# A change to a kernel

A Trainium2 kernel in raw Bass. Each change is traced through the code before it is run; then its result is given, and at the end why.

## The inputs

From the reference program:

~~~python
D_MODEL = 1024
BATCH = 1
SEQ = 512
DEPTH = 2
N_HEADS = 4
HEAD_DIM = D_MODEL // N_HEADS
BLOCK = 128
D_FF = 2816
N_EXPERTS = 8
TOP_K = 2
D_FF_EXPERT = D_FF // 4
PLE_DIM = 256
N_A = DEPTH // 2
N_B = DEPTH - N_A
N_DENSE = (DEPTH + 1) // 2
N_MOE = DEPTH // 2
DEEPNORM_ALPHA = (2.0 * DEPTH) ** 0.25
DEEPNORM_BETA = (8.0 * DEPTH) ** -0.25
FORGET_BIAS_INIT = 2.0
LN_EPS = 1e-5
kernel_name = "yoco_stickbreak_fox_moe_deepnorm"
_drawn_inputs = setup_inputs
def setup_inputs(seed: int = 0) -> dict:
    key = jax.random.key(seed)
    ks = jax.random.split(key, 20)
    d = D_MODEL
    f32 = jnp.float32
    sd = d ** -0.5
    beta = DEEPNORM_BETA
    nrm = lambda k, shape: jax.random.normal(k, shape, f32)
    x = nrm(ks[0], (BATCH, SEQ, d))
    p = nrm(ks[1], (DEPTH, BATCH, SEQ, PLE_DIM))
    qkv_col_scale = jnp.concatenate([jnp.ones((2 * d,), f32), jnp.full((d,), beta, f32)])
    a_w_qkv = nrm(ks[2], (N_A, d, 3 * d)) * sd * qkv_col_scale
    a_w_o = nrm(ks[3], (N_A, d, d)) * sd * beta
    kvf_col_scale = jnp.concatenate([jnp.ones((d,), f32), jnp.full((d,), beta, f32),
                                     jnp.ones((N_HEADS,), f32)])
    kvf_w = nrm(ks[4], (d, 2 * d + N_HEADS)) * sd * kvf_col_scale
    kvf_b_f = FORGET_BIAS_INIT + 0.1 * nrm(ks[5], (N_HEADS,))
    b_w_q = nrm(ks[6], (N_B, d, d)) * sd
    b_w_o = nrm(ks[7], (N_B, d, d)) * sd * beta
    ffn_w_gu = nrm(ks[8], (N_DENSE, d, 2 * D_FF)) * sd
    ffn_w_down = nrm(ks[9], (N_DENSE, D_FF, d)) * (D_FF ** -0.5) * beta
    moe_w_router = nrm(ks[10], (N_MOE, d, N_EXPERTS)) * sd
    moe_w_gu = nrm(ks[11], (N_MOE, N_EXPERTS, d, 2 * D_FF_EXPERT)) * sd
    moe_w_down = nrm(ks[12], (N_MOE, N_EXPERTS, D_FF_EXPERT, d)) * (D_FF_EXPERT ** -0.5) * beta
    ple_w_proj = nrm(ks[13], (DEPTH, PLE_DIM, d)) * (PLE_DIM ** -0.5) * beta
    ple_w_gate = nrm(ks[14], (DEPTH, d, d)) * sd
    ln_g = 1.0 + 0.02 * nrm(ks[15], (DEPTH, 2, d))
    ln_b = 0.02 * nrm(ks[16], (DEPTH, 2, d))
    return {"x": x, "p": p, "a_w_qkv": a_w_qkv, "a_w_o": a_w_o,
            "kvf_w": kvf_w, "kvf_b_f": kvf_b_f, "b_w_q": b_w_q, "b_w_o": b_w_o,
            "ffn_w_gu": ffn_w_gu, "ffn_w_down": ffn_w_down,
            "moe_w_router": moe_w_router, "moe_w_gu": moe_w_gu, "moe_w_down": moe_w_down,
            "ple_w_proj": ple_w_proj, "ple_w_gate": ple_w_gate,
            "ln_g": ln_g, "ln_b": ln_b}
def setup_inputs(seed=0):
    import zlib
    import numpy as np
    out = dict(_drawn_inputs(seed))
    spreads = {}
    factors = {'kvf_b_f': 64.0}
    for name, (base, spread) in spreads.items():
        noise = np.random.default_rng([zlib.crc32(name.encode()), seed]).standard_normal(out[name].shape)
        drawn = base * np.exp(spread * noise) if base else spread * noise
        out[name] = jnp.asarray(drawn.astype(out[name].dtype))
    for name, factor in factors.items():
        out[name] = (out[name] * factor).astype(out[name].dtype)
    return out
~~~

## The kernel

This version passes the check below. Parts that the changes do not touch are left out, as marked.

~~~python
from contextlib import ExitStack
import concourse.bass as bass
from concourse import mybir
F32 = mybir.dt.float32
R32 = mybir.dt.float32r
U32 = mybir.dt.uint32
I32 = mybir.dt.int32
ACT = mybir.ActivationFunctionType
ALU = mybir.AluOpType
AX = mybir.AxisListType
P = 128
SEQ = 512
D = 1024
KD = D // P
TT = SEQ // P
H = 4
DH = D // H
DT = DH // P
FF = 2816
KF = FF // P
NE = 8
FE = 704
FC = (3 * P, FE - 3 * P)
KE = -(-FE // P)
FE_LAST = FE - (KE - 1) * P
PD = 256
KP = PD // P
# ... lines 28 to 32 left out
BIG = 3e38
RAW = 4
SPLIT = 2
DEEP = 4
CH = 1536
WID = [SEQ - n * P for n in range(TT)]
OFF = [sum(WID[:n]) for n in range(TT)]
TRI = sum(WID)
# ... lines 41 to 46 left out
BASE, SIZE, COUNT, NEXT_SIZE = {}, {}, {}, {}
_at = 0
for _n, (_name, _count, _size) in enumerate(PHASES):
    BASE[_name], SIZE[_name], COUNT[_name] = _at, _size, _count
# ... lines 51 to 74 left out
    return 2 + t if half == 0 and n <= 2 else 4 + t
def share(t, n):
    return 1 if t < n - 1 else TT - n + 1
# ... lines 78 to 89 stand in the diff
    if name in EARLY and isinstance(q, int) and RAW * q + j < BASE[name] + 2:
        return [j + 2] if j == 0 else []
    return [j + 1]
def quads(eng, name, step, peel=False):
    first, rounds = BASE[name] // RAW, COUNT[name] // RAW
    start = 1 if name in EARLY else 0
# ... lines 96 to 108 left out
def build(nc, x, p, a_w_qkv, a_w_o, kvf_w, kvf_b_f, b_w_q, b_w_o, ffn_w_gu, ffn_w_down,
          moe_w_router, moe_w_gu, moe_w_down, ple_w_proj, ple_w_gate, ln_g, ln_b, out):
    with ExitStack() as ctx:
        base = (nc.sbuf_base + 63) // 64 * 64
        place = [base]
        def at(name, shape, dt, offset):
            return nc.alloc_sbuf_tensor_at(name, shape, dt, offset=offset)
        def sb(name, shape, dt=F32):
            n = 4
            for s in shape[1:]:
                n *= s
            t = at(name, shape, dt, place[0])
            place[0] += (n + 31) // 32 * 32
            return t
        def sem(name):
            return ctx.enter_context(nc.semaphore(name))
        x_exact = sb("x_exact", [P, KD, SEQ])
        work0 = place[0]
        x_hi = sb("x_hi", [P, KD, SEQ], R32)
        x_lo = sb("x_lo", [P, KD, SEQ], R32)
        raw = [sb(f"raw{i}", [P, CH]) for i in range(RAW)]
        w_hi = [sb(f"w_hi{i}", [P, CH], R32) for i in range(SPLIT)]
        w_lo = [sb(f"w_lo{i}", [P, CH], R32) for i in range(SPLIT)]
        ident = sb("ident", [P, P])
        ones = sb("ones", [P, P])
# ... lines 134 to 137 left out
        cum = sb("cum", [P, P])
        keep = sb("keep", [P, P])
        floor_a = sb("floor_a", [P, P])
        clip_b = sb("clip_b", [P, P])
        ln_rows = sb("ln_rows", [64, P])
        ln_cols = sb("ln_cols", [P, 64])
# ... lines 144 to 159 stand in the diff
        logits = sb("logits", [P, TT, NE])
        top = sb("top", [P, TT, NE])
        top_at = sb("top_at", [P, TT, NE], U32)
# ... lines 163 to 178 left out
        G = (place[0] + 63) // 64 * 64
        KB = 1024
# ... lines 181 to 183 left out
        q_hi = at("q_hi", [P, KD, SEQ], R32, G)
        q_lo = at("q_lo", [P, KD, SEQ], R32, G + 16 * KB)
        k_hi = at("k_hi", [P, KD, SEQ], R32, G + 32 * KB)
        k_lo = at("k_lo", [P, KD, SEQ], R32, G + 48 * KB)
        v_hi = at("v_hi", [P, TT, D], R32, G + 64 * KB)
        v_lo = at("v_lo", [P, TT, D], R32, G + 80 * KB)
# ... lines 190 to 226 left out
        raw_mem = work0 + 32 * KB
# ... lines 228 to 231 left out
        gate_lo = w_lo + [at(f"gate_lo{i}", [P, 2 * 512], R32, raw_mem + 6 * i * KB) for i in range(RAW)]
        wk = lambda name, shape, dt, o: at(name, shape, dt, work0 + o)
        ln_a = wk("ln_a", [P, TRI], F32, 0)
        sp = wk("sp", [P, TRI], F32, 5 * KB)
        sp_hi = wk("sp_hi", [P, TRI], R32, 10 * KB)
        sp_lo = wk("sp_lo", [P, TRI], R32, 15 * KB)
# ... lines 238 to 248 stand in the diff
        x_dram = nc.dram_tensor("x_dram", (SEQ, D), F32, kind="Internal").ap()
        y_dram = nc.dram_tensor("y_dram", (2 * SEQ + P, D), F32, kind="Internal").ap()
        raw_loaded = [sem(f"raw_loaded{i}") for i in range(RAW)]
        last_loaded = [sem(f"last_loaded{i}") for i in range(2)]
        small_loaded = sem("small_loaded")
# ... lines 254 to 260 left out
        chunk_done = sem("chunk_done")
        drained = sem("drained")
# ... lines 263 to 267 left out
        turned = sem("turned")
# ... lines 269 to 298 left out
        mixed = sem("mixed")
        mix_hi = sem("mix_hi")
        mix_lo = sem("mix_lo")
        f_done = sem("f_done")
        f_turned = sem("f_turned")
# ... lines 304 to 315 stand in the diff
        w_turned = sem("w_turned")
        wt_hi_ready = sem("wt_hi_ready")
        wt_ready = sem("wt_ready")
# ... lines 319 to 378 left out
        def _(sp_eng):
# ... lines 380 to 412 left out
            def load_small():
                sp_eng.dma_start(w_f[:, :, :], cols(kvf_w, 2 * D, H)).then_inc(small_loaded, 16)
                sp_eng.dma_start(w_r[:, :, :], cols(moe_w_router[0], 0, NE)).then_inc(small_loaded, 16)
# ... lines 416 to 422 stand in the diff
                    load_q(q, i, j, last)
            quads(sp_eng, "q0", q0_step)
            load_small()
            load_p(0)
            quads(sp_eng, "k0", from_cols(a_w_qkv[0], D))
            quads(sp_eng, "v0", v_step(a_w_qkv[0], 2 * D))
            quads(sp_eng, "o0", from_cols(a_w_o[0], 0))
            quads(sp_eng, "gu", gu_step)
# ... lines 431 to 441 stand in the diff
                if c < RAW:
                    sp_eng.wait_ge(lo_ready, L0 - RAW + c + 1)
                e, c = (e, c - RAW) if c >= RAW else (e - 1, c + 12 - RAW)
# ... lines 445 to 448 left out
            with experts(nc, sp_eng) as e:
                for c in range(8):
                    half, up, kh = c // 4, c // 2 % 2, c % 2
                    col = up * FE + half * FC[0]
                    src = moe_w_gu[0][bass.ds(e, 1), kh * 4 * P:(kh + 1) * 4 * P, col:col + FC[half]]
                    raw_free(e, c)
                    sp_eng.dma_start(flat(c % RAW, 4, FC[half]), src.rearrange("e (k p) n -> p (e k) n", p=P)
                                     ).then_inc(raw_loaded[c % RAW], 16)
                for c in range(4):
                    full, r0, col = (3, 2)[c % 2], c % 2 * 3 * P, c // 2 * 512
                    raw_free(e, 8 + c)
                    src = moe_w_down[0][bass.ds(e, 1), r0:r0 + full * P, col:col + 512]
                    sp_eng.dma_start(flat(c, 3, 512)[:, 0:full, :], src.rearrange("e (k p) n -> p (e k) n", p=P)
                                     ).then_inc(raw_loaded[c], 16)
                    if c % 2:
                        src = moe_w_down[0][bass.ds(e, 1), (KE - 1) * P:FE, col:col + 512]
                        sp_eng.dma_start(raw[c][0:FE_LAST, 1024:1536], src.rearrange("e p n -> (e p) n")
                                         ).then_inc(last_loaded[c // 2], 16)
            def gate1_step(q, i, j, last):
# ... lines 468 to 470 left out
                else:
                    sp_eng.wait_ge(lo_ready, L0 + 8 * NE + max(c - RAW, c - RAW + (c < RAW + 2)))
# ... lines 473 to 480 left out
            for t in range(TT):
                sp_eng.dma_start(y_one[:, t, :], y_dram[t * P:(t + 1) * P, :]).then_inc(y_first_loaded[t], 16)
                sp_eng.dma_start(y_two[:, t, :], y_dram[SEQ + t * P:SEQ + (t + 1) * P, :]).then_inc(y_loaded[t], 16)
            for t in range(TT):
                for h in range(2):
                    f = slice(h * 512, (h + 1) * 512)
                    sp_eng.wait_ge(out_ready, 2 * t + h + 1)
                    sp_eng.dma_start(out.rearrange("b (t p) d -> (b p) t d", p=P)[:, t, f], y_one[:, t, f]).then_inc(out_stored, 16)
            sp_eng.wait_ge(out_stored, 16 * 2 * TT)
# ... lines 490 to 496 stand in the diff
            pool.wait_ge(built, 1)
            cuts = [(ident, ALU.not_equal, 1.0, 1, -1),
                    (neg_incl_f, ALU.is_ge, 0.0, 1, -1),
                    (cum, ALU.is_ge, 0.0, -1, 1),
# ... lines 501 to 503 left out
            for t, op, fill, mult, step in cuts:
                pool.affine_select(out=t[:, :], in_=t[:, :], pattern=[[step, P]], compare_op=op, fill=fill,
                                   base=0, channel_multiplier=mult).then_inc(built, 1)
# ... lines 507 to 570 left out
        def _(pe):
            def mm3(o, s_hi, s_lo, m_hi, m_lo, start, stop):
                pe.matmul(o, s_hi, m_hi, start=start, stop=False, skip_group_check=True)
                pe.matmul(o, s_hi, m_lo, start=False, stop=False, skip_group_check=True)
                return pe.matmul(o, s_lo, m_hi, start=False, stop=stop, skip_group_check=True)
            def weights(q, j):
                pe.wait_ge(lo_ready, 4 * q + j + 1)
# ... lines 578 to 585 left out
                else:
                    pe.wait_ge(lo_ready, others_count(e, c))
# ... lines 588 to 594 stand in the diff
                            return
                        weights(q, 1)
                        free_of(DRAINED[name])
                        if name == "gate0":
                            pe.wait_ge(proj_out, 1)
                        for k in range(KD + LAG):
                            if k < KD:
                                pe.wait_ge(turned_lo if name == "q0" else x_ready, arriving + k + 1)
                            for c, kk in ((0, k), (1, k - LAG)):
                                if 0 <= kk < KD:
                                    w = slice(kk * P, (kk + 1) * P)
                                    mm = mm3(bank[c][:, :], w_hi[c][:, w], w_lo[c][:, w], m_hi[:, kk, :], m_lo[:, kk, :],
                                             kk == 0, kk == KD - 1)
                                    if kk == KD - 1:
                                        mm.then_inc(chunk_done, 1)
                        return
                    weights(q, j)
                    if name == "gate0" and i == 0 and j == 2:
                        pe.wait_ge(proj_out, 2)
                    if not isinstance(i, int) or i or ahead:
                        free_of(DRAINED[name] + 4 * i + j - 3)
                    elif j == 0:
                        free_of(DRAINED[name])
                    for k in range(KD):
                        w = slice(k * P, (k + 1) * P)
# ... lines 620 to 626 stand in the diff
                    if j % 2 == 0:
                        free_of(DRAINED[name] + (0 if i == 0 and j == 0 else 4 * i + j - 2))
                    for t in range(TT):
                        for k in range(4):
                            w, kk = slice(k * 256, (k + 1) * 256), j % 2 * 4 + k
                            mm = mm3(bank[j // 2 * 4 + t][:, 0:256], x_hi[:, kk, t * P:(t + 1) * P],
                                     x_lo[:, kk, t * P:(t + 1) * P], w_hi[j % 2][:, w], w_lo[j % 2][:, w],
                                     kk == 0, kk == KD - 1)
                    mm.then_inc(chunk_done, 1)
                quads(pe, name, step)
            def mean(n, k):
                name, per = (("o0", 1), ("down", 2), ("o1", 1))[n]
                pe.wait_ge(drained, DRAINED[name] + per * (k + 1))
# ... lines 640 to 648 left out
            def turn_p(layer):
                pe.wait_ge(p_loaded, 16 * (layer + 1))
                for k in range(KP):
                    for t in range(TT):
                        mm = pe.transpose(bank[6 + k][:, t * P:(t + 1) * P], p_tok[:, t, k * P:(k + 1) * P], ident[:, :])
                    mm.then_inc(turned, 1)
# ... lines 655 to 686 left out
            tiles("q0", x_hi, x_lo, arriving=0)
            tiles("k0", x_hi, x_lo, ahead=1)
# ... lines 689 to 736 left out
            tiles("gu", x_hi, x_lo, arriving=0)
            def down_step(q, i, j, last):
# ... lines 739 to 741 left out
                for k in range(KF // 2):
                    w, kk = slice(k * P, (k + 1) * P), j % 2 * (KF // 2) + k
                    mm = mm3(bank[j // 2][:, :], w_hi[j % 2][:, w], w_lo[j % 2][:, w], h_hi[:, kk, :], h_lo[:, kk, :],
                             kk == 0, kk == KF - 1)
                mm.then_inc(chunk_done, 1)
            pe.wait_ge(drained, DRAINED["down"])
# ... lines 748 to 753 left out
            tiles("gate0", x_hi, x_lo, arriving=KD)
            tiles("q1", x_hi, x_lo, arriving=2 * KD)
            pe.wait_ge(small_loaded, 48)
            pe.wait_ge(embedded, KD)
# ... lines 758 to 804 stand in the diff
                pe.wait_ge(wt_ready, TT * (h + 1))
                pe.wait_ge(mix_lo, KD + DT * h)
# ... lines 807 to 823 stand in the diff
            for k in range(KD):
                mean(2, k)
# ... lines 826 to 885 left out
            q0 = BASE["moe"] // RAW
            def first_half(t, c, e):
                half, up, kh = c // 4, c // 2 % 2, c % 2
                for k in range(4):
                    w, kk = slice(k * FC[half], (k + 1) * FC[half]), kh * 4 + k
# ... lines 891 to 894 left out
            def second_half(t, c):
                for k in range(3):
                    kk = c % 2 * 3 + k
# ... lines 898 to 983 left out
        def _(act):
            def split_hi(q, j, n, last64=None):
                act.wait_ge(raw_loaded[j], 16 * (q + 1))
                if not isinstance(q, int) or 4 * q + j >= SPLIT:
                    act.wait_ge(chunk_done, 4 * q + j - 1)
                if last64 is None:
                    act.copy(w_hi[j % 2][:, 0:n], raw[j][:, 0:n]).then_inc(hi_ready, 1)
                else:
                    act.wait_ge(last_loaded[j // 2], last64)
                    act.copy(w_hi[j % 2][:, 0:1024], raw[j][:, 0:1024])
                    act.copy(w_hi[j % 2][0:FE_LAST, 1024:1536], raw[j][0:FE_LAST, 1024:1536]).then_inc(hi_ready, 1)
            def second_early(name):
                split_hi(BASE[name] // RAW, 1, SIZE[name])
            def ahead(name, q, j, last):
                n = NEXT_SIZE[name] if last else SIZE[name]
                for c in ahead_of(name, j, q) if n else []:
                    split_hi(q + c // RAW, c % RAW, n)
            def deep_ahead(q, i, j):
                if 4 * i + j + DEEP - 1 < COUNT["gate1"]:
                    c = 4 * q + j + DEEP - 1
# ... lines 1004 to 1015 stand in the diff
                    if j % 2 == 0:
                        return
                    act.wait_ge(chunk_done, 4 * q + j + 1)
                    g = 2 * i + j // 2
                    for t in range(TT):
                        op = act.copy(v_hi[:, t, g * 256:(g + 1) * 256], bank[j // 2 * 4 + t][:, 0:256])
                    op.then_inc(out_hi, 2)
                quads(act, name, step, peel=True)
            def sum_hi(n, k):
                act.wait_ge(summed, KD * n + k + 1)
                act.copy(x_hi[:, k, :], x_exact[:, k, :]).then_inc(y_hi_ready, 1)
# ... lines 1027 to 1034 left out
            def project_out(j):
                act.wait_ge(chunk_done, BASE["proj0"] + j + 1)
# ... lines 1037 to 1100 left out
            tiles_hi("q0", q_hi, SCALE)
            tiles_hi("k0", k_hi)
            values_hi("v0")
            def mix_high(h):
                for d in range(DT):
                    act.wait_ge(mixed, DT * h + d + 1)
                    act.copy(q_hi[:, DT * (h % H) + d, :], bank[6 + d][:, :]).then_inc(mix_hi, 1)
            act.preload_act_table_set("natural_log_exp_and_others")
            act.wait_ge(drained, DRAINED["o0"])
            for h in range(H):
                for g, group in enumerate(((3, 2, 1), (0,))):
                    lo, hi = OFF[group[-1]], OFF[group[0]] + WID[group[0]]
# ... lines 1113 to 1119 left out
                    act.activation(ln_a[:, lo:hi], ln_a[:, lo:hi], ACT.Exp, scale=-1.0).then_inc(exped, 1)
                    act.wait_ge(exped, 2 * h + g + 1)
                    act.activation(ln_a[:, lo:hi], ln_a[:, lo:hi], ACT.Ln, bias=1.0).then_inc(logged, 1)
                for g, (lo, hi) in enumerate(((OFF[1], TRI), (0, OFF[1]))):
                    act.wait_ge(sp_ready, 2 * h + g + 1)
                    act.copy(sp_hi[:, lo:hi], sp[:, lo:hi]).then_inc(sp_hi_ready, 1)
# ... lines 1126 to 1136 left out
            def gu_step(q, i, j, last):
# ... lines 1138 to 1141 left out
                act.wait_ge(chunk_done, 4 * q + j + 1)
                act.activation(h_tmp[j // 2][:, :], bank[j - 1][:, :], ACT.Silu).then_inc(gated, 1)
                act.wait_ge(hidden, m + 1)
                act.copy(h_hi[:, m, :], h_tmp[j // 2][:, :]).then_inc(out_hi, 2)
            quads(act, "gu", gu_step, peel=True)
            residual_hi("down", 1)
            turned_p(0)
# ... lines 1149 to 1188 stand in the diff
                act.wait_ge(rows_turned, t + 1)
                act.copy(x_rows[:, t, 0:512], bank[t % 2 * 2][:, :])
                act.copy(x_rows[:, t, 512:1024], bank[t % 2 * 2 + 1][:, :]).then_inc(rows_copied, 1)
# ... lines 1192 to 1194 left out
            act.activation(g_exp[:, :], g_diff[:, :], ACT.Exp).then_inc(gate_exp, 1)
            turned_p(1)
            quads(act, "proj1", lambda q, i, j, last: ahead("proj1", q, j, last))
            q0 = BASE["moe"] // RAW
# ... lines 1199 to 1273 left out
            def spread(t):
                act.wait_ge(centre_ready, t + 1)
                act.activation(x_back[:, t, :], y_two[:, t, :], ACT.Square, bias=row_stats[:, 1, t:t + 1],
                               accum_out=row_stats[:, 2, t:t + 1]).then_inc(spread_ready, 1)
# ... lines 1278 to 1312 left out
        def _(dve):
            def minus(dst, a, b):
                return dve.tensor_tensor(dst, a, b, ALU.subtract)
            def split_lo(q, j, n, last64=False):
                dve.wait_ge(hi_ready, 4 * q + j + 1)
                if last64:
                    minus(w_lo[j % 2][:, 0:1024], raw[j][:, 0:1024], w_hi[j % 2][:, 0:1024].bitcast(F32))
                    minus(w_lo[j % 2][0:FE_LAST, 1024:1536], raw[j][0:FE_LAST, 1024:1536],
                          w_hi[j % 2][0:FE_LAST, 1024:1536].bitcast(F32)).then_inc(lo_ready, 1)
                else:
                    minus(w_lo[j % 2][:, 0:n], raw[j][:, 0:n], w_hi[j % 2][:, 0:n].bitcast(F32)).then_inc(lo_ready, 1)
            def second_early(name):
                split_lo(BASE[name] // RAW, 1, SIZE[name])
            def ahead(name, q, j, last):
# ... lines 1327 to 1329 left out
            def deep_ahead(q, i, j):
                if 4 * i + j + DEEP - 1 < COUNT["gate1"]:
                    c, n = 4 * q + j + DEEP - 1, SIZE["gate1"]
                    dve.wait_ge(hi_ready, c + 1)
                    minus(w_lo[c % DEEP][:, 0:n], raw[c % RAW][:, 0:n], w_hi[c % DEEP][:, 0:n].bitcast(F32)
                          ).then_inc(lo_ready, 1)
# ... lines 1336 to 1347 stand in the diff
                    if j % 2 == 0:
                        return
                    g = 2 * i + j // 2
                    c = slice(g * 256, (g + 1) * 256)
                    dve.wait_ge(out_hi, OUT_HI[name] + 2 * (g + 1))
                    for t in range(TT):
                        op = low(v_lo[:, t, c], bank[j // 2 * 4 + t][:, 0:256], v_hi[:, t, c])
                    op.then_inc(drained, 2)
                quads(dve, name, step, peel=True)
            def sum_exact(k, psum):
                dve.scalar_tensor_tensor(out=x_exact[:, k, :], in0=x_exact[:, k, :], scalar=ALPHA, in1=psum,
                                         op0=ALU.mult, op1=ALU.add).then_inc(summed, 1)
# ... lines 1360 to 1365 left out
            def residual(name, n):
                def step(q, i, j, last):
                    ahead(name, q, j, last)
                    if name != "down":
                        dve.wait_ge(chunk_done, 4 * q + j + 1)
                        add_residual(n, 4 * i + j, bank[j][:, :]).then_inc(drained, 1)
                    elif j % 2:
                        dve.wait_ge(chunk_done, 4 * q + j + 1)
                        add_residual(n, 2 * i + j // 2, bank[j // 2][:, :]).then_inc(drained, 2)
                quads(dve, name, step, peel=True)
            def norm(n):
# ... lines 1377 to 1389 left out
                def scale(k):
# ... lines 1391 to 1457 left out
            tiles_lo("q0", q_hi, q_lo, SCALE)
            tiles_lo("k0", k_hi, k_lo)
# ... lines 1460 to 1465 left out
            for h in range(H):
                for g, group in enumerate(((3, 2, 1), (0,))):
                    lo, hi = OFF[group[-1]], OFF[group[0]] + WID[group[0]]
# ... lines 1469 to 1484 left out
                for g, n in enumerate(reversed(range(TT))):
                    dve.wait_ge(tail_done, TT * h + g + 1)
                    dve.tensor_tensor(a_diag[:, n, :], bank[n][:, 0:P], floor_a[:, :], ALU.min).then_inc(diag_cut, 1)
                if h:
                    dve.wait_ge(mixed, DT * h)
                for g, (lo, hi) in enumerate(((OFF[1], TRI), (0, OFF[1]))):
                    dve.wait_ge(a_ready, TT * h + (TT - 1, TT)[g])
                    dve.tensor_copy(a_hi[:, lo:hi], ln_a[:, lo:hi]).then_inc(a_hi_ready, 1)
                    dve.wait_ge(a_hi_ready, 2 * h + g + 1)
                    minus(a_lo[:, lo:hi], ln_a[:, lo:hi], a_hi[:, lo:hi].bitcast(F32)).then_inc(a_lo_ready, 1)
# ... lines 1495 to 1497 left out
            def gu_step(q, i, j, last):
# ... lines 1499 to 1503 left out
                dve.tensor_tensor(t[:, :], t[:, :], bank[j][:, :], ALU.mult).then_inc(hidden, 1)
                dve.wait_ge(out_hi, OUT_HI["gu"] + 2 * (m + 1))
                minus(h_lo[:, m, :], t[:, :], h_hi[:, m, :].bitcast(F32)).then_inc(drained, 2)
            quads(dve, "gu", gu_step, peel=True)
            residual("down", 1)
            turned_p(0)
            norm(1)
            gate(0)
# ... lines 1512 to 1571 stand in the diff
            dve.wait_ge(router_done, 1)
            dve.tensor_copy(logits_e[:, :], bank[5][0:NE, :]).then_inc(route_step, 1)
# ... lines 1574 to 1580 left out
            minus(g_diff[:, :], top[:, :, 1], top[:, :, 0]).then_inc(route_step, 1)
# ... lines 1582 to 1592 left out
            dve.tensor_tensor(sel_any[:, :, :], sel[:, 0, :, :], sel[:, 1, :, :], ALU.add).then_inc(route_step, 1)
# ... lines 1594 to 1653 left out
            q0 = BASE["moe"] // RAW
# ... lines 1655 to 1787 left out
~~~

## The check

Each version is built for the chip and then run in the instruction-level simulator with its race detector on. The run must end, and the outputs must be finite and agree with the reference within bounds. A version can fail by a data race, a semaphore race, a deadlock, NaN or inf, wrong values, a read of memory that it has not written, or a refusal by the build. The simulator fills memory that was never written with NaN and refuses most reads of bytes that still belong to an earlier tile. The race detector takes semaphore waits and drains, with what follows from them, as order. Queue order serves between TensorE's matmuls and transposes, except in the row-tile case below; on another engine it does not order a compute instruction's write after an earlier compute instruction's read, whatever the distance. It also counts as data races, when nothing orders them, two engines on one PSUM bank and 32-partition quadrant, reads included; two matmuls from different row tiles of one tiling mode into one bank and quadrant; and two Pool instructions in which different Q7 cores both read or both write the same 16 partitions, the cores being counted from each operand's start partition. A wait on an engine's compute instruction covers its earlier compute instructions. Most reads of SBUF or PSUM bytes last written under another tensor's name are refused, padding included.

## Change 1, to the kernel above

~~~diff
--- before.py
+++ after.py
@@ -78,12 +78,12 @@
 DRAINED, _n = {}, 0
 for _name in ("q0", "k0", "v0", "o0", "gu", "down", "proj0", "gate0", "q1", "k1", "v1", "o1", "proj1", "turn", "gate1"):
     DRAINED[_name] = _n
-    _n += 0 if _name == "proj0" else COUNT.get(_name, KD)
+    _n += 0 if _name in ("proj0", "v1") else COUNT.get(_name, KD)
 OUT_HI, _n = {}, 0
-for _name in ("q0", "k0", "v0", "gu", "q1", "k1", "v1"):
+for _name in ("q0", "k0", "v0", "gu", "q1", "k1"):
     OUT_HI[_name] = _n
     _n += COUNT[_name]
-EARLY = ("q0", "gu", "gate0", "q1")
+EARLY = ("q0", "gu", "gate0", "q1", "o1")
 LAG = 3
 GATED = {"gu": 0, "gate0": KF, "gate1": KF + KD}
 def ahead_of(name, j, q):
@@ -144,16 +144,16 @@
         w_f = sb("w_f", [P, KD, H])
         w_r = sb("w_r", [P, KD, NE])
         b_f = sb("b_f", [P, H])
+        zb = at("zb", [P, TRI], F32, place[0])
         g_row = at("g_row", [P, D], F32, place[0])
         p_tok = sb("p_tok", [P, TT, PD])
         f_row = at("f_row", [H, SEQ], F32, place[0])
         b_row = at("b_row", [P, D], F32, place[0])
         h_tmp = [sb(f"h_tmp{i}", [P, SEQ]) for i in range(2)]
         eps = sb("eps", [P, 1])
-        log_f = sb("log_f", [P, TT, H])
+        head_rows = sb("head_rows", [P, H])
         f_abs = sb("f_abs", [P, TT, H])
         f_pre = sb("f_pre", [P, TT, H])
-        c_col = sb("c_col", [P, TT, H])
         neg_max = sb("neg_max", [P, TT])
         row_sum = sb("row_sum", [P, TT])
         row_inv = sb("row_inv", [P, TT])
@@ -238,11 +238,14 @@
         a_hi = wk("a_hi", [P, TRI], R32, 20 * KB)
         a_lo = wk("a_lo", [P, TRI], R32, 25 * KB)
         a_diag = wk("a_diag", [P, TT, P], F32, 30 * KB)
-        zb = wk("zb", [P, TRI], F32, 0)
-        wt_hi = wk("wt_hi", [P, TT, SEQ], R32, 5 * KB)
-        wt_lo = wk("wt_lo", [P, TT, SEQ], R32, 13 * KB)
-        c_row = wk("c_row", [P, H, SEQ], F32, 21 * KB)
-        c_diag = wk("c_diag", [P, TT, P], F32, 29 * KB)
+        wt = at("wt", [P, 4, KD, SEQ], R32, G)
+        tail = [raw_mem + (6 * i + 4) * KB for i in range(RAW + 2 * SPLIT)]
+        t_side = at("t_side", [P, SEQ], R32, tail[0])
+        s_all = at("s_all", [P, SEQ], F32, tail[1])
+        log_f = at("log_f", [P, TT, P], F32, tail[2])
+        turn_r = at("turn_r", [P, P], R32, tail[3])
+        mask_r = at("mask_r", [P, P], R32, tail[3] + 512)
+        s_side = [at(f"s_side{h}", [P, SEQ], R32, tail[RAW + h]) for h in range(H)]
         WB = [(m + 1) * P for m in range(TT)]
         OB = [sum(WB[:m]) for m in range(TT)]
         bank = [ctx.enter_context(nc.psum_tensor(f"bank{i}", [P, 512], F32)) for i in range(8)]
@@ -304,12 +307,12 @@
         f_step = sem("f_step")
         f_act = sem("f_act")
         c_done = sem("c_done")
-        c_copied = sem("c_copied")
-        diag_ready = sem("diag_ready")
-        row_done = sem("row_done")
-        row_copied = sem("row_copied")
+        sides_ready = sem("sides_ready")
+        side_step = sem("side_step")
+        v_hi_ready = sem("v_hi_ready")
+        v_ready = sem("v_ready")
         z2_done = sem("z2_done")
-        z2_step = sem("z2_step")
+        max_ready = sem("max_ready")
         e_ready = sem("e_ready")
         inv_ready = sem("inv_ready")
         w_ready = sem("w_ready")
@@ -416,7 +419,7 @@
                 sp_eng.dma_start(b_f[:, :], kvf_b_f.rearrange("(a h) -> a h", a=1).to_broadcast([P, H])).then_inc(small_loaded, 16)
             def load_p(layer):
                 if layer:
-                    sp_eng.wait_ge(turned, KD + KP + 1)
+                    sp_eng.wait_ge(w_turned, TT * H)
                 sp_eng.dma_start(p_tok[:, :, :], p[layer].rearrange("b (t p) d -> (b p) t d", p=P)).then_inc(p_loaded, 16)
             def q0_step(q, i, j, last):
                 if 4 * i + j >= 2:
@@ -431,11 +434,11 @@
             quads(sp_eng, "down", down_step)
             quads(sp_eng, "proj0", from_cols(ple_w_proj[0], 0, KP, 256))
             quads(sp_eng, "gate0", from_cols(ple_w_gate[0], 0))
-            load_p(1)
             quads(sp_eng, "q1", from_cols(b_w_q[0], 0))
             quads(sp_eng, "k1", from_cols(kvf_w, 0))
             quads(sp_eng, "v1", v_step(kvf_w, D))
             quads(sp_eng, "o1", from_cols(b_w_o[0], 0))
+            load_p(1)
             quads(sp_eng, "proj1", from_cols(ple_w_proj[1], 0, KP, 256))
             q0 = BASE["moe"] // RAW
             def raw_free(e, c):
@@ -490,7 +493,7 @@
         @block.gpsimd
         def _(pool):
             fills = [(ident, 0.0), (ones, 1.0), (mean_f, 1.0 / D), (neg_incl_f, -1.0), (cum, 1.0), (keep, 1.0),
-                     (floor_a, 0.0), (clip_b, BIG)]
+                     (floor_a, 0.0), (clip_b, 0.0)]
             for t, v in fills:
                 last = pool.memset(t[:, :], v)
             last.then_inc(built, 1)
@@ -588,7 +591,7 @@
             def free_of(value):
                 if not isinstance(value, int) or value > 0:
                     pe.wait_ge(drained, value)
-            def tiles(name, m_hi, m_lo, ahead=0, slots=SPLIT, arriving=None):
+            def tiles(name, m_hi, m_lo, ahead=0, slots=SPLIT, arriving=None, between={}):
                 def step(q, i, j, last):
                     if arriving is not None and isinstance(i, int) and i == 0 and j < 2:
                         if j:
@@ -620,7 +623,20 @@
                         mm = mm3(bank[j][:, :], w_hi[j % slots][:, w], w_lo[j % slots][:, w], m_hi[:, k, :], m_lo[:, k, :],
                                  k == 0, k == KD - 1)
                     mm.then_inc(chunk_done, 1)
+                    if isinstance(i, int) and 4 * i + j in between:
+                        between[4 * i + j]()
                 quads(pe, name, step)
+            def value_chunk(c):
+                weights(BASE["v1"] // RAW + c // RAW, c % RAW)
+                if c and c % 2 == 0:
+                    pe.wait_ge(v_ready, TT * (c // 2))
+                for t in range(TT):
+                    for k in range(4):
+                        w, kk = slice(k * 256, (k + 1) * 256), c % 2 * 4 + k
+                        mm = mm3(bank[4 + t // 2][:, t % 2 * 256:(t % 2 + 1) * 256], x_hi[:, kk, t * P:(t + 1) * P],
+                                 x_lo[:, kk, t * P:(t + 1) * P], w_hi[c % 2][:, w], w_lo[c % 2][:, w],
+                                 kk == 0 and t % 2 == 0, kk == KD - 1)
+                mm.then_inc(chunk_done, 1)
             def values(name):
                 def step(q, i, j, last):
                     weights(q, j)
@@ -758,47 +774,39 @@
             for k in range(KD):
                 mm = pe.matmul(bank[4][0:H, :], w_f[:, k, :], x_exact[:, k, :], start=k == 0, stop=k == KD - 1)
             mm.then_inc(f_done, 1)
-            tiles("k1", x_hi, x_lo, ahead=1)
-            pe.wait_ge(f_step, 1)
-            for t in range(TT):
-                mm = pe.transpose(bank[5][:, t * H:(t + 1) * H], f_row[:, t * P:(t + 1) * P], ident[0:H, 0:H])
-            mm.then_inc(f_turned, 1)
-            pe.wait_ge(f_step, 2)
-            values("v1")
-            pe.wait_ge(drained, DRAINED["o1"] - 2)
-            pe.wait_ge(f_step, 4)
-            for t in range(TT):
-                for m in range(t + 1):
-                    mm = pe.matmul(bank[0][:, t * H:(t + 1) * H], (cum if m == t else ones)[:, :], log_f[:, m, :],
-                                   start=m == 0, stop=m == t)
-            mm.then_inc(c_done, 1)
-            def gate_rows():
-                for h in range(H):
-                    pe.wait_ge(diag_ready, h + 1)
-                    if h >= 2:
-                        pe.wait_ge(row_copied, h - 1)
-                    for t in range(TT):
-                        mm = pe.matmul(bank[4 + h % 2][:, t * P:(t + 1) * P], ones[:, :], c_diag[:, t, :], start=True, stop=True)
-                    mm.then_inc(row_done, 1)
+            def turn_f():
+                pe.wait_ge(f_step, 1)
+                for t in range(TT):
+                    mm = pe.transpose(bank[5][:, t * H:(t + 1) * H], f_row[:, t * P:(t + 1) * P], ident[0:H, 0:H])
+                mm.then_inc(f_turned, 1)
+            def add_gates():
+                pe.wait_ge(f_step, 4)
+                for t in range(TT):
+                    for m in range(t + 1):
+                        mm = pe.matmul(bank[6][:, t * P:(t + 1) * P], log_f[:, m, :], (cum if m == t else ones)[:, :],
+                                       start=m == 0, stop=m == t)
+                mm.then_inc(c_done, 1)
+            tiles("k1", x_hi, x_lo, ahead=1, between={0: turn_f, 3: add_gates})
             def scores_b(h):
+                pe.wait_ge(sides_ready, h + 1)
                 for m in range(TT):
                     if h:
-                        pe.wait_ge(z2_step, 3 * (TT * (h - 1) + m) + 1)
+                        pe.wait_ge(wt_ready, TT * (h - 1) + m + 1)
+                    else:
+                        pe.wait_ge(drained, DRAINED["k1"] + 4 + m + 1)
                     for d in range(DT):
                         f = DT * h + d
-                        mm = mm3(bank[m][:, 0:WB[m]], q_hi[:, f, m * P:(m + 1) * P], q_lo[:, f, m * P:(m + 1) * P],
-                                 k_hi[:, f, 0:WB[m]], k_lo[:, f, 0:WB[m]], d == 0, d == DT - 1)
-                    mm.then_inc(z2_done, 1)
+                        mm3(bank[m][:, 0:WB[m]], q_hi[:, f, m * P:(m + 1) * P], q_lo[:, f, m * P:(m + 1) * P],
+                            k_hi[:, f, 0:WB[m]], k_lo[:, f, 0:WB[m]], d == 0, False)
+                    pe.matmul(bank[m][:, 0:WB[m]], t_side[:, m * P:(m + 1) * P], s_side[h][:, 0:WB[m]],
+                              start=False, stop=False, skip_group_check=True)
+                    pe.matmul(bank[m][:, m * P:WB[m]], turn_r[:, :], mask_r[:, :],
+                              start=False, stop=True, skip_group_check=True).then_inc(z2_done, 1)
             def turn_b(h):
                 for m in range(TT):
-                    s = TT * h + m
-                    pe.wait_ge(w_ready, s + 1)
-                    if s >= 2:
-                        pe.wait_ge(wt_ready, s - 1)
-                    else:
-                        pe.wait_ge(row_copied, H)
+                    pe.wait_ge(w_ready, TT * h + m + 1)
                     for n in range(m + 1):
-                        mm = pe.transpose(bank[4 + m % 2][:, n * P:(n + 1) * P],
+                        mm = pe.transpose(bank[m][:, n * P:(n + 1) * P],
                                           zb[:, OB[m] + n * P:OB[m] + (n + 1) * P], ident[:, :])
                     mm.then_inc(w_turned, 1)
             def mix_b(h):
@@ -807,17 +815,18 @@
                 for d in range(DT):
                     c = slice(h * DH + d * P, h * DH + (d + 1) * P)
                     for n in range(TT):
-                        mm = mm3(bank[6 + d][:, n * P:], v_hi[:, n, c], v_lo[:, n, c], wt_hi[:, n, n * P:], wt_lo[:, n, n * P:],
-                                 n == 0, n == TT - 1)
-                    mm.then_inc(mixed, 1)
-            pe.wait_ge(c_copied, 1)
+                        if d == 0:
+                            pe.wait_ge(v_ready, TT * h + n + 1)
+                        mm = mm3(bank[6 + d][:, n * P:], v_hi[:, n, c], v_lo[:, n, c], wt[:, n, DT * h, n * P:],
+                                 wt[:, n, DT * h + 1, n * P:], n == 0, n == TT - 1)
+                mm.then_inc(mixed, DT)
             scores_b(0)
-            pe.wait_ge(drained, DRAINED["o1"])
-            gate_rows()
             for h in range(H):
+                value_chunk(2 * h)
+                turn_b(h)
+                value_chunk(2 * h + 1)
                 if h + 1 < H:
                     scores_b(h + 1)
-                turn_b(h)
                 mix_b(h)
             pe.wait_ge(mix_lo, 2 * KD)
             tiles("o1", q_hi, q_lo)
@@ -1004,12 +1013,22 @@
                     act.wait_ge(raw_loaded[c % RAW], 16 * (c // RAW + 1))
                     act.wait_ge(chunk_done, c + 1 - DEEP)
                     act.copy(w_hi[c % DEEP][:, 0:SIZE["gate1"]], raw[c % RAW][:, 0:SIZE["gate1"]]).then_inc(hi_ready, 1)
-            def tiles_hi(name, dst, scale=1.0):
+            def tiles_hi(name, dst, scale=1.0, between={}):
                 def step(q, i, j, last):
                     ahead(name, q, j, last)
                     act.wait_ge(chunk_done, 4 * q + j + 1)
                     act.activation(dst[:, 4 * i + j, :], bank[j][:, :], ACT.Copy, scale=scale).then_inc(out_hi, 1)
+                    if isinstance(i, int) and 4 * i + j in between:
+                        between[4 * i + j]()
                 quads(act, name, step, peel=True)
+            def split_value(c):
+                c += BASE["v1"]
+                split_hi(c // RAW, c % RAW, SIZE["v1"])
+            def value_hi(g):
+                act.wait_ge(chunk_done, BASE["v1"] + 2 * g + 2)
+                for t in range(TT):
+                    act.copy(v_hi[:, t, g * 256:(g + 1) * 256], bank[4 + t // 2][:, t % 2 * 256:(t % 2 + 1) * 256]
+                             ).then_inc(v_hi_ready, 1)
             def values_hi(name):
                 def step(q, i, j, last):
                     ahead(name, q, j, last)
@@ -1149,40 +1168,41 @@
             norm(1)
             gate(0, 1)
             tiles_hi("q1", q_hi, SCALE)
-            tiles_hi("k1", k_hi)
-            act.preload_act_table_set("natural_log_exp_and_others")
-            act.wait_ge(f_step, 2)
-            act.activation(f_abs[:, :, :], f_pre[:, :, :], ACT.Abs).then_inc(f_act, 1)
-            act.wait_ge(f_act, 1)
-            act.activation(f_abs[:, :, :], f_abs[:, :, :], ACT.Exp, scale=-1.0).then_inc(f_act, 1)
-            act.wait_ge(f_act, 2)
-            act.activation(f_abs[:, :, :], f_abs[:, :, :], ACT.Ln, bias=1.0).then_inc(f_act, 1)
-            values_hi("v1")
-            act.wait_ge(drained, DRAINED["o1"])
+            def gate_logs():
+                act.preload_act_table_set("natural_log_exp_and_others")
+                act.wait_ge(f_step, 2)
+                act.activation(f_abs[:, :, :], f_pre[:, :, :], ACT.Abs).then_inc(f_act, 1)
+                act.wait_ge(f_act, 1)
+                act.activation(f_abs[:, :, :], f_abs[:, :, :], ACT.Exp, scale=-1.0).then_inc(f_act, 1)
+                act.wait_ge(f_act, 2)
+                act.activation(f_abs[:, :, :], f_abs[:, :, :], ACT.Ln, bias=1.0).then_inc(f_act, 1)
+            tiles_hi("k1", k_hi, between={1: gate_logs})
+            def exp_b(h, m):
+                act.wait_ge(max_ready, TT * h + m + 1)
+                act.activation(zb[:, OB[m]:OB[m] + WB[m]], bank[m][:, 0:WB[m]], ACT.Exp, bias=neg_max[:, m:m + 1],
+                               accum_out=row_sum[:, m:m + 1]).then_inc(e_ready, 1)
+            def turned_b(h, m):
+                act.wait_ge(w_turned, TT * h + m + 1)
+                src = bank[m][:, 0:WB[m]].rearrange("p (n t) -> p n t", t=P)
+                act.copy(wt[:, 0:m + 1, DT * h, m * P:(m + 1) * P], src).then_inc(wt_hi_ready, 1)
+            def mix_high_b(h):
+                act.wait_ge(mixed, KD + DT * (h + 1))
+                for d in range(DT):
+                    act.copy(q_hi[:, DT * h + d, :], bank[6 + d][:, :]).then_inc(mix_hi, 1)
             for h in range(H):
-                act.wait_ge(row_done, h + 1)
-                act.copy(c_row[:, h, :], bank[4 + h % 2][:, :]).then_inc(row_copied, 1)
-            def exp_b(h, m):
-                s = TT * h + m
-                act.wait_ge(z2_step, 3 * s + 3)
-                z = zb[:, OB[m]:OB[m] + WB[m]]
-                act.activation(z, z, ACT.Exp, bias=neg_max[:, m:m + 1], accum_out=row_sum[:, m:m + 1]
-                               ).then_inc(e_ready, 1)
-            def turned_b(h):
-                for m in range(TT):
-                    s = TT * h + m
-                    act.wait_ge(w_turned, s + 1)
-                    if m == 0 and h:
-                        act.wait_ge(mixed, KD + DT * h)
-                    src = bank[4 + m % 2][:, 0:WB[m]].rearrange("p (n t) -> p n t", t=P)
-                    act.copy(wt_hi[:, 0:m + 1, m * P:(m + 1) * P], src).then_inc(wt_hi_ready, 1)
-            for h in range(H):
+                if h:
+                    value_hi(h - 1)
                 for m in range(TT):
                     exp_b(h, m)
+                split_value(2 * h + 1)
                 if h:
-                    mix_high(H + h - 1)
-                turned_b(h)
-            mix_high(2 * H - 1)
+                    mix_high_b(h - 1)
+                for m in range(TT):
+                    turned_b(h, m)
+                split_value(2 * h + 2)
+            value_hi(H - 1)
+            second_early("o1")
+            mix_high_b(H - 1)
             residual_hi("o1", 2)
             norm(2)
             for t in range(TT):
@@ -1336,12 +1356,23 @@
             def low(dst, psum, hi, scale=1.0):
                 return dve.scalar_tensor_tensor(out=dst, in0=psum, scalar=scale, in1=hi.bitcast(F32),
                                                 op0=ALU.mult, op1=ALU.subtract)
-            def tiles_lo(name, hi, lo, scale=1.0):
+            def tiles_lo(name, hi, lo, scale=1.0, between={}):
                 def step(q, i, j, last):
                     ahead(name, q, j, last)
                     dve.wait_ge(out_hi, OUT_HI[name] + 4 * i + j + 1)
                     low(lo[:, 4 * i + j, :], bank[j][:, :], hi[:, 4 * i + j, :], scale).then_inc(drained, 1)
+                    if isinstance(i, int) and 4 * i + j in between:
+                        between[4 * i + j]()
                 quads(dve, name, step, peel=True)
+            def split_value(c):
+                c += BASE["v1"]
+                split_lo(c // RAW, c % RAW, SIZE["v1"])
+            def value_lo(g):
+                c = slice(g * 256, (g + 1) * 256)
+                for t in range(TT):
+                    dve.wait_ge(v_hi_ready, TT * g + t + 1)
+                    low(v_lo[:, t, c], bank[4 + t // 2][:, t % 2 * 256:(t % 2 + 1) * 256], v_hi[:, t, c]
+                        ).then_inc(v_ready, 1)
             def values_lo(name):
                 def step(q, i, j, last):
                     ahead(name, q, j, last)
@@ -1512,60 +1543,72 @@
             tiles_lo("q1", q_hi, q_lo, SCALE)
             dve.wait_ge(f_done, 1)
             dve.tensor_copy(f_row[:, :], bank[4][0:H, :]).then_inc(f_step, 1)
-            tiles_lo("k1", k_hi, k_lo)
-            dve.wait_ge(f_turned, 1)
-            dve.wait_ge(small_loaded, 48)
-            for t in range(TT):
-                op = dve.tensor_tensor(f_pre[:, t, :], bank[5][:, t * H:(t + 1) * H], b_f[:, :], ALU.add)
-            op.then_inc(f_step, 1)
-            dve.wait_ge(f_act, 1)
-            dve.tensor_scalar(f_pre[:, :, :], f_pre[:, :, :], 0.0, None, ALU.min).then_inc(f_step, 1)
-            dve.wait_ge(f_step, 3)
-            dve.wait_ge(f_act, 3)
-            minus(log_f[:, :, :], f_pre[:, :, :], f_abs[:, :, :]).then_inc(f_step, 1)
-            values_lo("v1")
-            dve.wait_ge(c_done, 1)
-            dve.tensor_copy(c_col[:, :, :], bank[0][:, 0:TT * H].rearrange("p (t h) -> p t h", h=H)).then_inc(c_copied, 1)
-            dve.wait_ge(c_copied, 1)
+            def gate_sums():
+                dve.wait_ge(f_turned, 1)
+                dve.wait_ge(small_loaded, 48)
+                for t in range(TT):
+                    op = dve.tensor_tensor(f_pre[:, t, :], bank[5][:, t * H:(t + 1) * H], b_f[:, :], ALU.add)
+                op.then_inc(f_step, 1)
+                dve.memset(log_f[:, :, :], 0.0).then_inc(side_step, 1)
+                dve.tensor_reduce(head_rows[:, :], ident[:, :].rearrange("p (g r) -> p r g", g=4)[:, 0:H, :], AX.X, ALU.add)
+                dve.memset(s_all[0:64, :], 1.0)
+                for t in range(TT):
+                    dve.tensor_copy(t_side[64:128, t * P:(t + 1) * P], ones[64:128, :])
+                dve.tensor_copy(turn_r[:, :], ident[:, :])
+                dve.tensor_copy(mask_r[:, :], clip_b[:, :]).then_inc(side_step, 1)
+            def gate_lows():
+                dve.wait_ge(f_act, 1)
+                dve.tensor_scalar(f_pre[:, :, :], f_pre[:, :, :], 0.0, None, ALU.min).then_inc(f_step, 1)
+                dve.wait_ge(f_step, 3)
+                dve.wait_ge(f_act, 3)
+                dve.wait_ge(side_step, 2)
+                for g in range(4):
+                    op = minus(log_f[:, :, 32 * g:32 * g + H], f_pre[:, :, :], f_abs[:, :, :])
+                op.then_inc(f_step, 1)
+            def sides():
+                dve.wait_ge(c_done, 1)
+                c = bank[6][:, :]
+                dve.tensor_copy(t_side[0:64, :], c[0:64, :])
+                dve.tensor_copy(s_side[0][64:128, :], c[64:128, :]).then_inc(side_step, 1)
+                dve.wait_ge(side_step, 3)
+                dve.tensor_scalar(s_all[64:96, :], s_side[0][64:96, :].bitcast(F32), -1.0, None, ALU.mult)
+                dve.tensor_tensor(s_all[96:128, :], s_side[0][96:128, :].bitcast(F32), c[96:128, :], ALU.subtract)
+                low(t_side[32:64, :], c[32:64, :], t_side[32:64, :]).then_inc(side_step, 1)
+                dve.wait_ge(side_step, 4)
+                for h in range(H):
+                    dve.tensor_scalar(s_side[h][:, :], s_all[:, :], head_rows[:, h:h + 1], None, ALU.mult
+                                      ).then_inc(sides_ready, 1)
+            tiles_lo("k1", k_hi, k_lo, between={1: gate_sums, 2: gate_lows, 4: sides})
+            def max_b(h, m):
+                dve.wait_ge(z2_done, TT * h + m + 1)
+                dve.tensor_reduce(neg_max[:, m:m + 1], bank[m][:, 0:WB[m]], AX.X, ALU.max, negate=True).then_inc(max_ready, 1)
+            def weights_b(h, m):
+                s = TT * h + m
+                z = zb[:, OB[m]:OB[m] + WB[m]]
+                dve.wait_ge(e_ready, s + 1)
+                dve.reciprocal(row_inv[:, m:m + 1], row_sum[:, m:m + 1]).then_inc(inv_ready, 1)
+                dve.wait_ge(inv_ready, s + 1)
+                dve.tensor_scalar(z, z, row_inv[:, m:m + 1], None, ALU.mult).then_inc(w_ready, 1)
+            def turned_b(h, m):
+                dve.wait_ge(wt_hi_ready, TT * h + m + 1)
+                src = bank[m][:, 0:WB[m]].rearrange("p (n t) -> p n t", t=P)
+                t = slice(m * P, (m + 1) * P)
+                low(wt[:, 0:m + 1, DT * h + 1, t], src, wt[:, 0:m + 1, DT * h, t]).then_inc(wt_ready, 1)
             for h in range(H):
                 if h:
-                    dve.wait_ge(row_done, h)
-                for t in range(TT):
-                    op = dve.tensor_scalar(c_diag[:, t, :], ident[:, :], c_col[:, t, h:h + 1], None, ALU.mult)
-                op.then_inc(diag_ready, 1)
-            def scores_b(h):
+                    value_lo(h - 1)
                 for m in range(TT):
-                    s = TT * h + m
-                    z, d = zb[:, OB[m]:OB[m] + WB[m]], zb[:, OB[m] + m * P:OB[m] + WB[m]]
-                    dve.wait_ge(z2_done, s + 1)
-                    if m == 0:
-                        dve.wait_ge(row_copied, h + 1)
-                    if h:
-                        dve.wait_ge(w_turned, TT * (h - 1) + m + 1)
-                    dve.scalar_tensor_tensor(out=z, in0=bank[m][:, 0:WB[m]], scalar=c_col[:, m, h:h + 1],
-                                             in1=c_row[:, h, 0:WB[m]], op0=ALU.add, op1=ALU.subtract).then_inc(z2_step, 1)
-                    dve.wait_ge(z2_step, 3 * s + 1)
-                    dve.tensor_tensor(d, d, clip_b[:, :], ALU.min).then_inc(z2_step, 1)
-                    dve.wait_ge(z2_step, 3 * s + 2)
-                    dve.tensor_reduce(neg_max[:, m:m + 1], z, AX.X, ALU.max, negate=True).then_inc(z2_step, 1)
-            def weights_b(h):
+                    max_b(h, m)
                 for m in range(TT):
-                    s = TT * h + m
-                    z = zb[:, OB[m]:OB[m] + WB[m]]
-                    dve.wait_ge(e_ready, s + 1)
-                    dve.reciprocal(row_inv[:, m:m + 1], row_sum[:, m:m + 1]).then_inc(inv_ready, 1)
-                    dve.wait_ge(inv_ready, s + 1)
-                    dve.tensor_scalar(z, z, row_inv[:, m:m + 1], None, ALU.mult).then_inc(w_ready, 1)
-            for h in range(H):
-                scores_b(h)
+                    weights_b(h, m)
+                split_value(2 * h + 1)
                 if h:
                     mix_low(H + h - 1)
-                weights_b(h)
                 for m in range(TT):
-                    s = TT * h + m
-                    dve.wait_ge(wt_hi_ready, s + 1)
-                    src = bank[4 + m % 2][:, 0:WB[m]].rearrange("p (n t) -> p n t", t=P)
-                    low(wt_lo[:, 0:m + 1, m * P:(m + 1) * P], src, wt_hi[:, 0:m + 1, m * P:(m + 1) * P]).then_inc(wt_ready, 1)
+                    turned_b(h, m)
+                split_value(2 * h + 2)
+            value_lo(H - 1)
+            second_early("o1")
             mix_low(2 * H - 1)
             residual("o1", 2)
             norm(2)
~~~

### Trace

1. The hunks, in order.
   - Tables: v1 leaves `DRAINED` and `OUT_HI`; o1 joins `EARLY`.
   - SBUF: `zb` moves to `place[0]`, over `g_row`, `p_tok` and 1 KiB of `h_tmp`/`f_row`. `head_rows` is new and `c_col` goes. `wt` overlays q/k at G. `t_side`, `s_all`, `log_f`, `turn_r`, `mask_r` and `s_side` sit in the 2 KiB tails of the raw/w buffers.
   - Semaphores: `sides_ready`, `side_step`, `v_hi_ready`, `v_ready` and `max_ready` are new.
   - SP: `load_p(1)` moves after o1 and waits on `w_turned`.
   - Pool: `clip_b` is filled with 0.
   - PE: `between` hooks, `value_chunk` (banks 4, 5), `add_gates` (bank 6), gates and mask inside `scores_b`, `turn_b` in banks 0-3, and `mix_b` from `wt`.
   - ACT and DVE: matching steps, with the v1 drains interleaved per head.

2. Counts. Does dropping v1 shift later thresholds? `value_lo` increments `v_ready` and not `drained`, and `value_hi` increments `v_hi_ready` and not `out_hi`, so zero v1 increments match the tables. `chunk_done` still rises once per value chunk, 8 in all. `split_value` at h=0 takes chunks 1 and 2, and at h=3 takes 7 and 8. Chunk 8 is o1 chunk 0, and `second_early("o1")` takes o1 chunk 1. Then `ahead_of` returns [2] at j=0, [] at j=1 and [3] at j=2. No chunk is missed or doubled.

3. Tails. Each raw/w buffer holds 1536*4 = 6 KiB, and a 1024-element chunk fills the first 4 KiB. `t_side` is 512*4 = 2 KiB at +4 KiB, which fits. `log_f` is 4*128*4 = 2 KiB, and `turn_r` and `mask_r` take 512 B each. "down" used 1408 columns, but it ends before these writes. The moe loads fill 1536 columns, but only after o1. Every byte of `t_side` is written: rows 0:64 from `c`, rows 64:128 from `ones`. `s_all` is written in 0:64, 64:96 and 96:128. DVE's reads are covered by waits on `side_step`, and PE's reads in `scores_b` by its wait on `sides_ready`.

4. The gate algebra. `head_rows[p, r]` is 1 where p % 32 == r. The four row groups pair c-high with 1, c-low with 1, 1 with -c-high, and 1 with (c-high minus c), giving c_t - c_s for one head. The mask product `turn_r.T @ mask_r` adds `mask_r` to the diagonal block. The `clip_b` cut's fill is on a left-out line; a large negative fill used with `min` before also serves when added to 0.

5. `between` on k1. PE runs chunk 0 and then `turn_f`. DVE after tile 1 runs `gate_sums` (`f_step` 2). ACT after tile 1 runs `gate_logs` (`f_act` 3). DVE after tile 2 runs `gate_lows` (`f_step` 4). PE after chunk 3 runs `add_gates`, and DVE after tile 4 runs `sides`. No cycle appears. Whether `quads` passes an integer `i` there is decided on left-out lines.

6. `wt` overlay. `wt[:, n, DT*h]` is slot DT*h of q_hi, q_lo, k_hi or k_lo for n = 0..3. Does a write hit a live slot? ACT waits `w_turned` for head h, and PE issues those transposes after `scores_b(h)`, whose reads of these slots have then completed. `scores_b(h+1)` reads slots 2h+2 and 2h+3, which are untouched. `mix_high_b(h)` overwrites the q_hi slots only after `mixed` reaches KD + 2(h+1), which `mm.then_inc(mixed, DT)` gives after both d. Closed.

7. `zb`. It spans 1280*4 = 5 KiB from `place[0]`; `f_row` starts at +4 KiB. PE reads `f_row` in `turn_f` before `f_turned`, and `exp_b` follows that chain. `load_p(1)` waits `w_turned` at 16, the last PE read of `zb`. Nothing the SP loads earlier depends on it.

8. Banks 0-3. `turn_b` writes `bank[m]` after `w_ready`, which follows `e_ready` and `max_ready`. The DVE residue read waits on `wt_hi_ready` for the same m, and ACT then moves to bank m+1. `scores_b(h+1)` waits `wt_ready`. One engine holds each bank at a time.

9. Banks 4 and 5, written by `value_chunk`. The target is `bank[4 + t // 2][:, t % 2 * 256:...]`, so t=0 and t=1 share bank 4, and t=2 and t=3 share bank 5. The start flag is `kk == 0 and t % 2 == 0`: t=0 clears the bits of all of bank 4, then t=1 overwrites its cleared columns. For c=2 PE waits `v_ready` 4, after every read of group 0. PE against the readers is closed.

10. Do the two readers of banks 4 and 5 exclude each other? ACT `value_hi(0)` waits for the second value chunk, then issues four copies, each ending `).then_inc(v_hi_ready, 1)`. Copy t=0 reads bank 4 columns 0-255 and raises `v_hi_ready` to 1. Copy t=1 reads bank 4 columns 256-511 with no wait before it. DVE `value_lo(0)` at t=0 runs `dve.wait_ge(v_hi_ready, TT * g + t + 1)`, which is 1, then reads `bank[4 + t // 2][:, t % 2 * 256:...]`, again bank 4 columns 0-255. That wait covers ACT's copy t=0 only.

11. Could another edge order ACT's copy t=1 against DVE's read t=0? ACT waits on nothing from DVE inside the loop, and DVE waits for 2 only before its t=1 read. Copy t=1 and the t=0 residue are therefore unordered, on all 128 partitions and so all four quadrants of bank 4. The PSUM page of the Trainium skill states that ScalarE and VectorE accesses to one bank and quadrant collide, reads against reads and disjoint columns included. The same pair recurs in bank 5: copy t=3 against the DVE read at t=2, where the wait is 3. It repeats for g = 1, 2 and 3, with waits 5, 9 and 13 at t=0.

12. The older `values_hi` put t in separate banks `j // 2 * 4 + t` and raised `out_hi` once, after all four copies, so its DVE reads followed every ACT read. The new form both packs two t into a bank and signals per t, which removes that protection.

13. Remaining places. `mix_high_b` increments per d, and banks 6 and 7 are distinct per d, so a residue read of bank 6 beside a copy of bank 7 does not collide; `mix_low`'s lines are left out. The `sides` reads of bank 6 end before `sides_ready`, ahead of `mix_b(0)`. Across heads, DVE needs `v_hi_ready` from ACT, which needs chunk 2h+1, which needs the splits made in round h; PE's `mix_b(h)` comes after the `value_chunk` calls it depends on, so no deadlock appears.

14. Weighing. The fault of steps 10-11 is an ordering gap on every schedule, met first at `value_hi(0)` beside `value_lo(0)`. Nothing certain precedes it. The forecast is a PSUM bank conflict reported as a data race between ScalarE and VectorE in bank 4.

Verdict before the run: it fails with a data race (chance of passing: 5 in 100).

### Result

The version failed with a data race.

~~~text
PsumBankConflict: PSUM bank conflict (core 0): DVE READ(bank4) and the earlier Activation READ(bank4) both use PSUM bank 4, partitions 0-31, and nothing orders them: the earlier instruction is Activation instruction #400 and engine DVE is only synchronized with Activation instructions through #399.
Prior Instruction I-7253 : ACT TensorCopy out=[dt.float32r@v_hi_116_set+1024:[[4096, 128], [1, 256]]] in=[dt.float32@bank4_set+256:[[512, 128], [1, 256]]]  update:S[v_hi_ready]++1
Current Instruction I-8915 : DVE TensorScalarPtr wait:S[v_hi_ready]>=1 out=[dt.float32r@v_lo_117_set:[[4096, 128], [1, 256]]] in=[dt.float32@bank4_set:[[512, 128], [1, 256]], 1, dt.float32@v_hi_116_set:[[4096, 128], [1, 256]]] op0=AluOpType.mult reverse0=False op1=AluOpType.subtract reverse1=False apply_transpose=False is_tensor_scalar_addr=False is_scalar_tensor_tensor=True is_tensor_tensor_scan=False negate_second_output=False  update:S[v_ready]++1
~~~

## Trying a fix

Steps 10 and 11 found this fault. The message ties Activation #400, the copy from `bank4_set+256`, to the DVE read of bank 4 waiting `v_hi_ready` >= 1, which covers ACT only through #399. Each DVE read needs both copies of its bank counted, for all groups and bank 5 too.

~~~diff
--- before.py
+++ after.py
@@ -1371,5 +1371,5 @@
                 c = slice(g * 256, (g + 1) * 256)
                 for t in range(TT):
-                    dve.wait_ge(v_hi_ready, TT * g + t + 1)
+                    dve.wait_ge(v_hi_ready, TT * g + t // 2 * 2 + 2)
                     low(v_lo[:, t, c], bank[4 + t // 2][:, t % 2 * 256:(t % 2 + 1) * 256], v_hi[:, t, c]
                         ).then_inc(v_ready, 1)
~~~

The thresholds within a group become 2, 2, 4 and 4, so both ACT copies of bank 4 or 5 end before the first DVE read of it. ACT issues its four copies without waiting on DVE among them, so no cycle is added, and the last threshold, 16, equals the total. Before the next group's copies, PE's value chunks have waited on `v_ready`. The remaining risk is a second fault in the later heads, the side rows or left-out lines. Chance of passing: 82 in 100.

The patched version passed the check.

The pass confirms that with thresholds 2, 2, 4 and 4 in each group DVE reads bank 4 or 5 only after both ACT copies of it. The patch cures the fault. It gives up only the start of DVE's first read of a bank beside ACT's second copy, which was the collision itself; bank 4 may still be read beside ACT's copies of bank 5. The patched version was not run on a chip.

## Why change 1 failed

The deciding rule is that ScalarE and VectorE may not use one PSUM bank and 32-partition quadrant at once, reads and disjoint columns included. It stands in the check's description and on the Trainium skill's PSUM page. Before the change, one bank per token tile and a single `out_hi` increment after the four copies kept the readers apart.

A chip would be harmed if the two reads overlap in time: the skill page reports ScalarE and VectorE reads of one bank and quadrant raising `PSUM_COLLISION`, with wrong data for the readers. The kernel itself on a chip: not run.

The trace in hindsight. The forecast was right. Steps 10 and 11 decided it and hold.

Steps 4, 5 and 13 rested on left-out lines (the `clip_b` fill, `quads`, `mix_low`). The patched version keeps those lines, so its pass settles these doubts for the simulator. No second fault showed.

To carry over. When a change lets two engines use one PSUM bank, as by packing two tiles into it and signalling per tile, check that every pair of their accesses to the same 32-partition quadrant of that bank is ordered, reads and disjoint columns included.
